# A change to a kernel

A Trainium2 kernel in raw Bass. Each change is traced through the code before it is run; then its result is given, and at the end why.

## The inputs

From the reference program:

~~~python
D_MODEL = 1024
BATCH = 1
SEQ = 1024
DEPTH = 2
MIX_WIDTH = D_MODEL
A_WIDTH = MIX_WIDTH // 2
B_WIDTH = MIX_WIDTH - A_WIDTH
A_HEADS = 4
A_V_HEAD = A_WIDTH // A_HEADS
A_QK_HEAD = A_V_HEAD // 2
B_HEAD = 64
B_Q_HEADS = B_WIDTH // B_HEAD
B_KV_HEADS = 2
B_REP = B_Q_HEADS // B_KV_HEADS
GRID_W = 64
ROPE_THETA = 10000.0
NUM_BUCKETS = 32
MAX_DISTANCE = 128
Q_BLOCK = 128
EPS = 1e-6
SPLIT_SIZES = [A_WIDTH, A_WIDTH, A_WIDTH, A_WIDTH,
               B_WIDTH, B_KV_HEADS * B_HEAD, B_KV_HEADS * B_HEAD, B_WIDTH]
IN_COLS = sum(SPLIT_SIZES)
SPLIT_POINTS = [int(v) for v in np.cumsum(SPLIT_SIZES)[:-1]]
D_MIX = D_MODEL
A_WIDTH_2 = D_MIX // 2
A_GROUPS = 8
A_GDIM = A_WIDTH_2 // A_GROUPS
CHUNK = 128
B_HEADS = 8
HEAD_DIM = (D_MIX - A_WIDTH_2) // B_HEADS
B_WIDTH_2 = B_HEADS * HEAD_DIM
IDX_HEADS = 8
IDX_DIM = HEAD_DIM
TOPK_MAX = 256
LN_EPS = 1e-5
ALPHA = (2.0 * DEPTH) ** 0.25
BETA = (8.0 * DEPTH) ** -0.25
D_IN = sum(SPLITS)
_drawn_inputs = setup_inputs
def setup_inputs(seed=0):
    out = dict(first_inputs(seed))
    for name, value in second_inputs(seed + 1).items():
        if name != "x":
            out[name + "_2"] = value
    return out
def setup_inputs(seed=0):
    import zlib
    import numpy as np
    out = dict(_drawn_inputs(seed))
    spreads = {}
    factors = {'q_norm_g': 8.0,
     'k_norm_g': 8.0,
     'v_norm_g_2': 31.692,
     'v_norm_b_2': 29.407,
     'b_spatial_2': 8.0}
    for name, (base, spread) in spreads.items():
        noise = np.random.default_rng([zlib.crc32(name.encode()), seed]).standard_normal(out[name].shape)
        drawn = base * np.exp(spread * noise) if base else spread * noise
        out[name] = __import__('jax').numpy.asarray(drawn.astype(out[name].dtype))
    for name, factor in factors.items():
        out[name] = (out[name] * factor).astype(out[name].dtype)
    return out
~~~

## The kernel

This version passes the check below. Parts that the changes do not touch are left out, as marked.

~~~python
import math
from contextlib import ExitStack
import numpy as np
import concourse.bass as bass
from concourse import mybir
ALU = mybir.AluOpType
ACT = mybir.ActivationFunctionType
F32 = mybir.dt.float32
F32R = mybir.dt.float32r
I32 = mybir.dt.int32
BF16 = mybir.dt.bfloat16
I16 = mybir.dt.int16
U16 = mybir.dt.uint16
AX = mybir.AxisListType.X
P = 128
BANK = 512
D = 1024
S = 1024
# ... lines 19 to 21 left out
DEPTH = 2
HD = 64
A_HEADS = 4
B_HEADS = 8
# ... lines 26 to 31 left out
ALPHA = (2.0 * DEPTH) ** 0.25
MASKED = -1e30
EARLY = 2
_named = {}
def unique(name):
    _named[name] = _named.get(name, 0) + 1
# ... lines 38 to 47 stand in the diff
        self.sems.append(s)
        return s
    def sems_of(self, name, n):
        return [self.sem(f"{name}{i}") for i in range(n)]
# ... lines 52 to 66 stand in the diff
        def _(sp):
            for s in Phase.stale:
                sp.sem_clear(s)
    for s in Phase.stale:
        nc.release_semaphore(s)
    Phase.stale = []
class Steps:
    def __init__(self, eng, sem):
        self.eng, self.sem, self.n = eng, sem, 0
    def __call__(self, ins):
        self.n += 1
        ins.then_inc(self.sem, 1)
        self.eng.wait_ge(self.sem, self.n)
# ... lines 80 to 99 left out
def layer_constants():
    init = [0.8 - 0.6 * math.exp(-0.3 * l) for l in range(DEPTH)]
# ... lines 102 to 106 left out
def build(nc, a, out):
    with ExitStack() as ctx:
        def sb(name, shape, dt=F32, c=ctx):
            return c.enter_context(nc.sbuf_tensor(unique(name), shape, dt))
        ps = ctx.enter_context(nc.psum_tensor("ps", [P, 8, BANK], F32))
# ... lines 112 to 114 left out
        env = dict(ps=ps, ident=ident, ones_mean=ones_mean, nhalf=nhalf, sb=sb,
                   xcur=nc.dram_tensor("xcur", [S, D], F32, kind="Internal").ap(),
                   bias_rows=nc.dram_tensor("bias_rows", [A_HEADS, 2 * S], F32, kind="Internal"),
                   bias_tiles=nc.dram_tensor("bias_tiles", [A_HEADS * P, 2 * S - P], F32, kind="Internal").ap(),
                   gates=nc.dram_tensor("gates", [2, 8, P, BANK], F32, kind="Internal").ap(),
# ... lines 120 to 129 left out
        hh, hl = both_halves(nc, hs)
        early = early_chunks(nc, a, hs, "w_in", 0, 2048)
        opening_phase(nc, a, env, a["x"], env["g_cols"][:, 0, :], hh, hl, early)
        for l in range(DEPTH):
            hs, hh, hl, early = first_layer(nc, a, env, l, hs, hh, hl, early, a["x"] if l == 0 else env["xcur"],
                                            env["xcur"])
        first.close()
        for l in range(DEPTH):
            hs, hh, hl, early = second_layer(nc, a, env, l, hs, hh, hl, early, out if l == DEPTH - 1 else env["xcur"])
        hs.close()
        clear_stale(nc)
def opening_phase(nc, a, env, x_from, gain_cols, hh, hl, early):
# ... lines 142 to 149 left out
    with ExitStack() as c:
        def sb(name, shape, dt=F32):
            return c.enter_context(nc.sbuf_tensor(unique(name), shape, dt))
# ... lines 153 to 175 left out
        with Phase(nc) as ph:
            (zeroed, made, cond_in, lam_loaded, pos_in, bias_in, kept_in, mult, copied, stored, bent, dotted, exped,
             reduced, waved, own) = [ph.sem(n) for n in (
# ... lines 179 to 181 left out
            (sums, var_ready, rstd_ready, rows_ready, turned, gained, lo_done) = [ph.sem(n) for n in (
                "sums", "var_ready", "rstd_ready", "rows_ready", "turned", "gained", "lo_done")]
            @ph.sync
            def _(sp):
                for t in range(T):
                    sp.dma_start(xt[:, t, :], x_from[t * P:(t + 1) * P, :]).then_inc(x_in[t], 16)
# ... lines 188 to 195 left out
                for e, name in enumerate(("q_norm_g", "k_norm_g")):
                    sp.dma_start(env["qk_gain"][:, :, e, :], a[name].unsqueeze(0).broadcast_to([P, DEPTH, HD])).then_inc(
                        kept_in, 16)
                for ch, (tile, sem) in enumerate(early.slots):
                    sp.dma_start(tile, early.weights(ch)).then_inc(sem, 16)
# ... lines 201 to 219 left out
            def _(act):
# ... lines 221 to 229 left out
                act.dma_start(lam_in[:, :, :, :].rearrange("p l a d -> p l (a d)"),
                              a["diff_lambda"].rearrange("l a d -> l (a d)").unsqueeze(0).broadcast_to(
                                  [P, DEPTH, 4 * HD])).then_inc(lam_loaded, 16)
                act.dma_start(consts[:, :, :],
                              a["layer_constants"].unsqueeze(0).broadcast_to([P, DEPTH, 2])).then_inc(lam_loaded, 16)
# ... lines 235 to 273 left out
            def _(dve):
# ... lines 275 to 284 left out
                def split(u):
# ... lines 286 to 288 left out
                    nc.vector.scalar_tensor_tensor(hl[:, k, dst], ps[:, u % 4, :], gain_cols[:, k:k + 1],
                                                   hh[:, k, dst].bitcast(F32), ALU.mult, ALU.subtract).then_inc(lo_done, 1)
# ... lines 291 to 305 left out
                pairs = lam_in[:, :, :, :].rearrange("p l (c two) d -> p (l c) two d", two=2)
# ... lines 307 to 325 left out
class Early:
    def __init__(self, nc, tile, weights):
        self.weights, self.tile = weights, tile
        self.slots = [(tile[:, i, :], nc.alloc_semaphore(unique("early_in"))) for i in range(EARLY)]
# ... lines 330 to 336 left out
def first_project_phase(nc, a, env, l, hh, hl, bq, bkv, aq, ak, av, cos_sin, qk_gain, early):
    ps = env["ps"]
    R = 4
    BQ, BKV, GATE_A, GATE_B, AV, AQ, AK = range(7)
# ... lines 341 to 344 left out
    gates = (GATE_A, GATE_B)
# ... lines 346 to 354 left out
    with ExitStack() as c:
        def sb(name, shape, dt=F32):
            return c.enter_context(nc.sbuf_tensor(unique(name), shape, dt))
# ... lines 358 to 379 left out
        with Phase(nc) as ph:
            w_in, ada_in = ph.sems_of("w_in", R), ph.sems_of("ada_in", 2)
            (hi_done, lo_done, bank_done, act_emptied, dve_emptied, tanh_done, gate_out, ada_used, ada_out, squared,
             summed, powed, own) = [ph.sem(n) for n in (
# ... lines 384 to 390 left out
            def _(sp):
                for ch in range(C):
# ... lines 393 to 398 left out
                    for i, gate in enumerate(gates):
                        if ch == opens(gate) + R:
                            for b in range(8):
                                sp.wait_ge(dve_emptied, dve_base[gate] + b + 1)
                                sp.dma_start(env["gates"][i, b], into[gate][:, b, :]).then_inc(gate_out, 16)
# ... lines 404 to 410 left out
            def _(act):
# ... lines 412 to 441 left out
                def square(u):
                    t, j = units[u]
                    n = items[j][1] * HD
                    sem, value = emptied_at(BQ if j == 0 else BKV, t)
                    act.wait_ge(sem, value)
# ... lines 447 to 559 left out
            def _(pe):
                for ch in range(C):
# ... lines 562 to 565 left out
                    for b in range(8):
                        if k == 0 and g >= 1:
                            sem, value = emptied_at(g - 1, b)
                            pe.wait_ge(sem, value)
# ... lines 570 to 582 left out
def heads_phase(nc, env, tag, groups, queries, group_of, y_of, bias=None, load=(), ahead=(), gating=()):
    causal = bias is not None
    ps, ident = env["ps"], env["ident"]
    QB, RING, SLOTS, NS = 4, 16, 4, 4
    NP = len(group_of)
# ... lines 588 to 601 left out
    def keys(g):
        return (query_tile(g) + 1) * P if causal else S
    def ring_at(slot):
        return sum(keys(g) for g in range(slot))
    def tiles(n):
        return QB * (half_of(n) + 1) if causal else T
    def tile_lo(n, j):
        return max(0, j - QB * half_of(n)) * P if causal else 0
    stacks = []
    for p in range(NP):
# ... lines 612 to 618 left out
    for z, (_, at) in enumerate(stacks):
# ... lines 620 to 627 left out
    rank = {e: i for i, e in enumerate([e for e in order if e[0] == "attn"])}
    moved = {e: i + 1 for i, e in enumerate([e for e in order if e[0] == "stack"])}
    last_tile = [number["attn", n, tiles(n) - 1] + 1 for n in range(NSB)]
    last_rank = [rank["attn", n, tiles(n) - 1] + 1 for n in range(NSB)]
    stack_of = {what: z for z, (what, _) in enumerate(stacks)}
    with ExitStack() as c:
        def sb(name, shape, dt=F32):
            return c.enter_context(nc.sbuf_tensor(unique(tag + name), shape, dt))
        key_st = sb("key_stack", [P, NG, 2, S], F32R)
        query_st = sb("query_stack", [P, 2, 2, S], F32R)
        vv = sb("values", [P, NG, T, P], F32R)
        pr = sb("prob", [P, ring_at(RING)])
        stg = sb("stage", [P, NG, T, 2 * HD])
        zero = sb("zero", [P, 1])
        ath = sb("attn_t_hi", [P, SLOTS, BANK], F32R)
        atl = sb("attn_t_lo", [P, SLOTS, BANK], F32R)
        nm = sb("neg_max", [P, NS])
        sums = sb("sums", [P, NS])
        rr = sb("recip", [P, NS])
        o_hi = sb("o_hi", [P, BANK])
        o_lo = sb("o_lo", [P, BANK])
        def stack(z):
            what, i = stacks[z][0]
            return key_st[:, i, :, :] if what == "k" else query_st[:, i % 2, :, :]
        def scale_of(z):
            return 1.0 if stacks[z][0][0] == "k" else HD ** -0.5
        def bank(e):
            return 4 + number[e] % 3
# ... lines 656 to 659 left out
                return ps[:, pair:pair + 2, 0:kn // 2]
            return ps[:, pair, 0:kn]
        def row_view(row, g):
            kn = keys(g)
# ... lines 664 to 670 stand in the diff
                 "th_done", "tl_done", "pv_done", "o_read", "o_sum", "y_done", "zeroed", "biased", "mixed")]
            y_in = ph.sem(tag + "y_in")
            @ph.sync
            def _(sp):
                for dst, src in load:
                    sp.dma_start(dst, src).then_inc(y_in, 16)
                for dst, src, sem in ahead:
                    sp.dma_start(dst, src).then_inc(sem, 16)
            @ph.block.scalar
            def _(act):
                def take(e):
# ... lines 682 to 690 left out
                    kk, lo = rank[e], tile_lo(e[1], e[2])
                    if kk >= SLOTS:
                        act.wait_ge(pv_done, kk - SLOTS + 1)
                    nc.scalar.activation(ath[:, kk % SLOTS, lo:], ps[:, bank(e), lo:], ACT.Copy).then_inc(th_done, 1)
                def close(n):
                    rows = slice((n % 2) * HD, (n % 2 + 1) * HD)
                    act.wait_ge(pv_done, last_rank[n])
                    if n >= 1:
                        act.wait_ge(o_sum, n)
                    nc.scalar.activation(o_hi[rows, :], ps[0:HD, 7, :], ACT.Copy).then_inc(o_read, 1)
                    if n >= 1:
                        act.wait_ge(y_done, n)
                    nc.scalar.activation(o_lo[rows, :], ps[HD:2 * HD, 7, :], ACT.Copy).then_inc(o_read, 1)
# ... lines 704 to 723 left out
            def _(dve):
                def take(e):
# ... lines 726 to 735 left out
                    if kk >= SLOTS:
                        dve.wait_ge(pv_done, kk - SLOTS + 1)
# ... lines 738 to 770 left out
            def _(pool):
                def close(n):
                    rows = slice((n % 2) * HD, (n % 2 + 1) * HD)
                    pool.wait_ge(o_read, 2 * n + 2)
                    pool.wait_ge(normed, min(QB * n + READ, NB))
                    nc.gpsimd.tensor_tensor(o_lo[rows, :], o_lo[rows, :], o_hi[rows, :], ALU.add).then_inc(o_sum, 1)
# ... lines 777 to 780 left out
                    nc.gpsimd.tensor_tensor(y, y, o_lo[rows, :], ALU.mult).then_inc(y_done, 1)
                    pool.wait_ge(y_done, n + 1)
                def gate(z):
# ... lines 784 to 786 left out
                    nc.gpsimd.tensor_tensor(y, y, total, ALU.mult).then_inc(mixed, 1)
# ... lines 788 to 799 left out
            def _(pe):
                def turn(e):
                    i = number[e]
                    if i >= 3:
# ... lines 804 to 806 left out
                        else:
                            pe.wait_ge(tl_done, rank[before] + 1)
# ... lines 809 to 825 left out
                def product(e):
# ... lines 827 to 829 left out
                    kk, lo = rank[e], tile_lo(n, j)
# ... lines 831 to 834 left out
                    if j == 0 and n >= 1:
                        pe.wait_ge(o_read, 2 * n)
                    nc.tensor.matmul(ps[:, 7, lo:], v, ath[:, kk % SLOTS, lo:], start=(j == 0), stop=False)
                    nc.tensor.matmul(ps[:, 7, lo:], v, atl[:, kk % SLOTS, lo:], start=False,
                                     stop=(j == tiles(n) - 1)).then_inc(pv_done, 1)
                def scores(g):
# ... lines 841 to 849 left out
                    w = BANK if not causal else kn // 2 if kn > BANK else max(kn, 2 * P)
# ... lines 851 to 858 left out
                for g in range(START, END + 1):
                    for e in plan.get(g - 2, []):
                        product(e)
                    if g % 2 and 0 <= g + 1 < NB:
# ... lines 863 to 868 stand in the diff
    NB, NSB = T * A_HEADS, 2 * A_HEADS
    START, END = -2, NB + 13
    plan = {g: [] for g in range(START, END + 1)}
    for h in range(A_HEADS):
# ... lines 873 to 878 left out
    rank = {e: i for i, e in enumerate([e for e in order if e[0] == "attn"])}
# ... lines 880 to 882 left out
    def multiplied_all(n):
        return rank["attn", n, T - 1] + 1
# ... lines 885 to 887 left out
    with ExitStack() as c:
        def sb(name, shape, dt=F32):
            return c.enter_context(nc.sbuf_tensor(unique("a_" + name), shape, dt))
# ... lines 891 to 909 left out
        with Phase(nc) as ph:
            (nat_hi, nat_lo, v_hi, v_lo, turned, scored, shifted, exped, inverted, ratio_done, scaled, combined,
             th_done, tl_done, pv_done, o_read, mean_done, sq4_done, var_done, pow_done, diag_done, spread, o_scaled,
             y_done) = [ph.sem("a_" + n) for n in (
# ... lines 914 to 942 left out
            def _(act):
                def take(e):
# ... lines 945 to 953 left out
                    if kk >= SLOTS:
                        act.wait_ge(pv_done, kk - SLOTS + 1)
                    nc.scalar.activation(ath[:, kk % SLOTS, :], ps[:, bank(e), :], ACT.Copy).then_inc(th_done, 1)
                def read_out(n):
                    act.wait_ge(pv_done, multiplied_all(n))
                    if n >= 2:
                        act.wait_ge(y_done, n - 1)
                    nc.scalar.activation(osb[:, n % 2, :], ps[:, 6, :], ACT.Copy, scale=gain).then_inc(o_read, 1)
                    if n >= 1:
                        act.wait_ge(mean_done, n)
                    nc.scalar.activation(osq[:, :], ps[:, 6, :], ACT.Square).then_inc(o_read, 1)
# ... lines 965 to 974 left out
                for g in range(START, END + 1):
# ... lines 976 to 982 left out
                    if i == 3 and 0 <= h < A_HEADS:
                        if h >= 2:
                            act.wait_ge(pv_done, multiplied_all(2 * (h - 2) + 1))
# ... lines 986 to 1058 left out
            def _(pool):
# ... lines 1060 to 1076 left out
                def gate(n):
# ... lines 1078 to 1081 left out
                    nc.gpsimd.tensor_tensor(y, osb[:, n % 2, :].rearrange("p (t c) -> p t c", c=P),
                                            gate_at(n), ALU.mult).then_inc(y_done, 1)
# ... lines 1084 to 1091 left out
            def _(pe):
                def turn(e):
                    i = number[e]
                    if i >= 2:
# ... lines 1096 to 1098 left out
                        else:
                            pe.wait_ge(tl_done, rank[before] + 1)
# ... lines 1101 to 1113 left out
                def product(e):
# ... lines 1115 to 1117 left out
                    kk, h = rank[e], n // 2
# ... lines 1119 to 1121 left out
                    if j == 0 and n >= 1:
                        pe.wait_ge(o_read, 2 * n)
# ... lines 1124 to 1127 left out
                    nc.tensor.matmul(ps[:, 6, :], v_l, p_h, start=False, stop=(j == T - 1)).then_inc(pv_done, 1)
# ... lines 1129 to 1143 left out
                def mean(n):
                    pe.wait_ge(o_read, 2 * n + 2)
# ... lines 1146 to 1155 left out
                for g in range(START, END + 3):
# ... lines 1157 to 1159 left out
                        scores(g)
                    if due(g, 12) is not None:
                        mean(due(g, 12))
                    if due(g, 14) is not None:
# ... lines 1164 to 1170 stand in the diff
    R, FIRST = 3, 3
    DVE_FULL = K // 2 if rms else 0
    raw, full, rows_of = free[0:R], free[R], free[R + 1:R + len(post)]
    O = len(opened)
    xt, yt, nt = late[0:4], late[4:6], late[6:8]
    with ExitStack() as c:
        def sb(name, shape, dt=F32):
            return c.enter_context(nc.sbuf_tensor(unique(name), shape, dt))
# ... lines 1179 to 1182 left out
        mv = sb("o_mv", [P, 2, T, 2])
        rstd = sb("o_rstd", [P, 2, T])
        nb = sb("o_shift", [P, 2, T])
        emits = {s: [] for s in range(T + 4)}
# ... lines 1187 to 1193 stand in the diff
                 "rows_in", "src_hi", "src_lo", "w_hi", "w_lo", "prod_done", "freed", "x_new", "normed", "rows_done",
                 "turned", "full_act", "full_dve", "out_hi", "out_lo", "own")]
            squared, var_done, root, shifted = [ph.sems_of(n, 2) for n in ("squared", "var_done", "root", "shifted")]
            part_in, mod_bias, mod_sum, mod_taken, gate_out = [ph.sem(n) for n in (
# ... lines 1198 to 1200 left out
            def raw_of(k):
                return opened[k][0] if k < O else raw[(k - O) % R]
            def pair(t):
                return ps[:, 2 * (t % 3):2 * (t % 3) + 2, :].rearrange("p b n -> p (b n)")
            def by_tile(chunk):
                return chunk.rearrange("p (t c) -> p t c", c=P)
            def stat(row, e, t):
# ... lines 1208 to 1213 stand in the diff
                    sp.dma_start(raw_of(k), w_out(k)).then_inc(w_in[(k - O) % R], 16)
                    if k == O + R - 1:
                        for line, src in zip(rows_of, post[1:]):
                            sp.dma_start(line, src).then_inc(rows_in, 16)
                        if mod is not None:
                            sp.dma_start(full, row(a["b_ada_2"][mod, 2 * D:])).then_inc(mod_bias, 16)
                if mod is not None:
                    sp.wait_ge(w_lo, K)
                    for i in range(R):
                        sp.dma_start(raw[i], env["ada_sums"][mod, :, i * D:(i + 1) * D]).then_inc(part_in, 16)
                sp.wait_ge(src_lo, K)
                for t in range(4):
                    sp.dma_start(xt[t], x_from[tokens(t), :]).then_inc(x_in[t], 16)
                if early is not None:
                    for ch, (tile, sem) in enumerate(early.slots):
                        sp.dma_start(tile, early.weights(ch)).then_inc(sem, 16)
                for t in range(T):
                    if t == 2 and mod is not None:
                        sp.wait_ge(mod_taken, 4)
                        sp.dma_start(env["gate_rows"][mod], raw[0]).then_inc(gate_out, 16)
                    sp.wait_ge(x_new, t + 1)
                    sp.dma_start(x_to[tokens(t), :], xt[t % 4]).then_inc(stored[t % 4], 16)
                    if t + 4 < T:
                        if following is not None:
                            sp.wait_ge(rows_done, t + 1)
                        sp.wait_ge(stored[t], 16)
                        sp.dma_start(xt[t], x_from[tokens(t + 4), :]).then_inc(x_in[t], 16)
                for t in range(4):
                    sp.wait_ge(stored[t], 32)
                if mod is not None:
                    sp.wait_ge(gate_out, 16)
            @ph.block.scalar
            def _(act):
# ... lines 1247 to 1266 left out
                def emit(t):
                    scale, shift = following[0], following[1]
                    act.wait_ge(turned, t + 1)
                    if t == 0 and mod is not None:
# ... lines 1271 to 1273 left out
                    for k in range(K - DVE_FULL):
                        ins = nc.scalar.activation(full[:, k * P:(k + 1) * P], ps[:, 6 + k // 4, k % 4 * P:(k % 4 + 1) * P],
                                                   ACT.Identity, scale=scale[:, k:k + 1],
                                                   bias=0.0 if shift is None else shift[:, k:k + 1])
                    ins.then_inc(full_act, 1)
                    act.wait_ge(full_act, t + 1)
                    if DVE_FULL:
# ... lines 1281 to 1289 stand in the diff
                    else:
                        act.wait_ge(w_in[(k - O) % R], 16 * ((k - O) // R + 1))
                    nc.scalar.activation(wh[:, k, :], raw_of(k), ACT.Copy).then_inc(w_hi, 1)
                for s in range(T + 4):
                    if rms:
                        if s < T:
                            square_y(s)
                        if following is not None and not centred and 1 <= s <= T:
# ... lines 1298 to 1302 left out
                    if following is not None and 1 <= s <= T:
                        norm_x(s - 1)
            @ph.block.vector
            def _(dve):
# ... lines 1307 to 1343 left out
                def emit(t):
# ... lines 1345 to 1361 left out
                    nc.vector.tensor_tensor(hl[:, :, tokens(t)], full.rearrange("p (k c) -> p k c", c=P),
                                            hh[:, :, tokens(t)].bitcast(F32), ALU.subtract).then_inc(out_lo, 1)
# ... lines 1364 to 1383 left out
                for s in range(T + 4):
# ... lines 1385 to 1398 left out
                    else:
# ... lines 1400 to 1406 left out
                        if 1 <= s <= T:
                            finish_ln(s - 1)
                            if following is not None:
# ... lines 1410 to 1417 left out
            @ph.block.gpsimd
            def _(pool):
# ... lines 1420 to 1423 left out
                for s in range(T + 1):
                    if s < T:
                        power(0, s)
                    if following is not None and s >= 1:
                        power(1, s - 1)
            @ph.block.tensor
            def _(pe):
                def multiply(t, ks):
                    for k in ks:
                        pe.wait_ge(src_lo, k + 1)
                        pe.wait_ge(w_lo, k + 1)
                        s_h, s_l = hh[:, k, tokens(t)], hl[:, k, tokens(t)]
# ... lines 1436 to 1442 left out
                def turn(t):
                    if following is None:
                        return
                    pe.wait_ge(rows_done, t + 1)
                    if t == 0 and mod is not None:
                        pe.wait_ge(mod_taken, 4)
                    if t >= 1:
                        pe.wait_ge(full_act, t)
                        if DVE_FULL:
                            pe.wait_ge(full_dve, t)
                    for k in range(K):
# ... lines 1454 to 1459 stand in the diff
                            multiply(t, [lag - t])
                if mod is not None:
                    pe.wait_ge(part_in, 16 * R)
# ... lines 1463 to 1468 left out
                for t in range(FIRST, T):
                    pe.wait_ge(freed, t - 2)
                    multiply(t, range(K // 2))
                    if t == 3 and mod is not None:
# ... lines 1473 to 1489 left out
def both_halves(nc, c):
    hh = c.enter_context(nc.sbuf_tensor(unique("hh"), [P, K, S], F32R, side="right"))
    hl = c.enter_context(nc.sbuf_tensor(unique("hl"), [P, K, S], F32R, side="right"))
    return hh, hl
def early_chunks(nc, a, c, name, l, c0):
    tile = c.enter_context(nc.sbuf_tensor(unique("w_early"), [P, EARLY, BANK], F32, side="right"))
    return Early(nc, tile, lambda ch: a[name][l, ch * P:(ch + 1) * P, c0:c0 + BANK])
def opening_rows(nc, c, w_out):
    tile = c.enter_context(nc.sbuf_tensor(unique("o_raw"), [P, 2, D], F32, side="right"))
    return [(tile[:, i, :], w_out(i), nc.alloc_semaphore(unique("opened"))) for i in range(2)]
def first_layer(nc, a, env, l, hs, hh, hl, early, x_from, x_to):
    following = ExitStack()
    with ExitStack() as outer:
        def sb(name, shape, dt=F32, c=outer):
            return c.enter_context(nc.sbuf_tensor(unique(name), shape, dt))
        aq = sb("aq", [P, T, 512])
        bq = sb("bq", [P, T, 512])
        bkv = sb("bkv", [P, T, 256])
        with ExitStack() as qs:
            ak = sb("ak", [P, T, 512], c=qs)
            av = sb("av", [P, T, 512], c=qs)
            first_project_phase(nc, a, env, l, hh, hl, bq, bkv, aq, ak, av, env["cos_sin"], env["qk_gain"][:, l],
                                early)
            hs.close()
            diff_phase(nc, env, aq, ak, av, [env["gates"][0, n] for n in range(2 * A_HEADS)],
                       env["neg_lam"][:, l:l + 1], env["g_sub"][:, l:l + 1], l == 0)
        y_b = sb("y_b", [P, 4, S])
        def w_out(k):
# ... lines 1518 to 1524 stand in the diff
                    load=[(y_b[:, n // 2, n % 2 * BANK:(n % 2 + 1) * BANK], env["gates"][1, n]) for n in range(8)],
                    ahead=opening)
        rs.close()
        if l == DEPTH - 1:
# ... lines 1529 to 1531 left out
        hh, hl = both_halves(nc, following)
        early = early_chunks(nc, a, following, *(("w_in", l + 1, 2048) if l < DEPTH - 1 else ("w_in_2", 0, 2688)))
        closing_phase(nc, a, env,
                      lambda k: aq[:, :, k * P:(k + 1) * P] if k < 4 else y_b[:, k - 4, :].rearrange("p (t c) -> p t c", c=P),
                      w_out, x_from, x_to, hh, hl,
# ... lines 1537 to 1543 stand in the diff
    R = 4
    Q_IDX, V, KEYS = range(3)
    columns = [[(2688, 512)], [(512, 512)], [(2048, 2 * HD), (3144, 2 * HD)]]
    width = [sum(n for _, n in parts) for parts in columns]
    into = {Q_IDX: [q_idx], V: [v], KEYS: [kv, k_wide]}
# ... lines 1549 to 1554 left out
    with ExitStack() as c:
        def sb(name, shape, dt=F32):
            return c.enter_context(nc.sbuf_tensor(unique(name), shape, dt))
        raw = early.ring(sb("w_raw", [P, R - EARLY, BANK]), R)
# ... lines 1559 to 1564 left out
        with Phase(nc) as ph:
            w_in = ph.sems_of("w_in", R)
            hi_done, lo_done, bank_done, act_emptied, dve_emptied, own = [ph.sem(n) for n in (
# ... lines 1568 to 1587 left out
            @ph.block.scalar
            def _(act):
                def loads_before(ch):
                    return sum(len(columns[i // K]) for i in range(ch % R, ch + 1, R) if i >= EARLY)
                for ch in range(C):
                    n = width[ch // K]
                    if ch < EARLY:
                        act.wait_ge(early.slots[ch][1], 16)
# ... lines 1596 to 1613 left out
            def _(dve):
# ... lines 1615 to 1623 left out
                def rotate_queries(t):
                    sem, value = emptied(Q_IDX, t)
                    dve.wait_ge(sem, value)
# ... lines 1627 to 1629 left out
                def statistics(t):
                    sem, value = emptied(V, t)
                    dve.wait_ge(sem, value)
# ... lines 1633 to 1663 left out
            def _(pe):
                for ch in range(C):
# ... lines 1666 to 1669 left out
                    for b in range(8):
                        if k == 0 and g >= 1:
                            sem, value = emptied(g - 1, b)
                            pe.wait_ge(sem, value)
# ... lines 1674 to 1679 left out
def select_project_phase(nc, a, env, l, hh, hl, q, kv, v, v_mean, v_rstd, bs, y, masks, mask_at, early):
    ps, rope2 = env["ps"], env["rope2"]
    R = 3
    Q, GATE_B, GATE_A, U = range(4)
# ... lines 1684 to 1686 left out
    FIRST, BITS, HALF_RANGE = TOPK // P, 16, 1 << 16
# ... lines 1688 to 1698 left out
    with ExitStack() as c:
        def sb(name, shape, dt=F32):
            return c.enter_context(nc.sbuf_tensor(unique(name), shape, dt))
# ... lines 1702 to 1728 left out
        with Phase(nc) as ph:
            w_in = ph.sems_of("w_in", R)
            (hi_done, lo_done, bank_done, emptied, tanh_done, gated, rows_in, v_ready, turned, k_turned, own, keys_ready,
             counted, judged, moved, pool_own, above, spatial_w_in, spatial_b_in, masked, mixed, weighed,
             mixed_out) = [ph.sem(n) for n in (
# ... lines 1734 to 1756 left out
            def _(act):
# ... lines 1758 to 1789 left out
                for ch in range(C):
                    if ch < EARLY:
                        act.wait_ge(early.slots[ch][1], 16)
# ... lines 1793 to 1814 left out
                for z, (p, h) in enumerate(units):
                    act.wait_ge(mixed, z + 1)
# ... lines 1817 to 1819 left out
            def _(dve):
# ... lines 1821 to 1862 left out
                for half in range(2):
                    if half:
                        dve.wait_ge(moved, 2 * BITS)
                    for j, qb in enumerate(BY_ACT):
                        last = mark(low_halves(qb, negcut[:, j:j + 1], ALU.add) if half else order_bits(qb))
                    after(last)
                    nc.vector.memset(negcut[:, :], 0.5 - HALF_RANGE / 2 if half else 0.5).then_inc(keys_ready, 1)
                    for qb in BY_DVE:
                        last = mark(low_halves(qb, column(cut, qb), ALU.subtract) if half else order_bits(qb))
                    after(last)
                    last = mark(nc.vector.memset(cut[:, 0:4], HALF_RANGE / 2 - 0.5 if half else -0.5))
# ... lines 1874 to 1886 left out
                for qb in BY_DVE:
                    last = count(qb, column(cut, qb), scores(qb), ALU.is_gt)
                after(last)
                mark(nc.vector.tensor_scalar(count_of[:, 0:4], count_of[:, 0:4], -1.0, float(TOPK), ALU.mult, ALU.add))
                last = mark(nc.vector.tensor_scalar(minus[:, 0:4], cut[:, 0:4], -1.0, None, ALU.mult))
                after(last)
                for i, qb in enumerate([3, 2, 7, 4, 6, 5]):
                    n = (qb + 1) * P
                    equal, negative = work[:, 0, 0:n], column(minus, qb)
                    rank = work[:, 0, BANK:BANK + n] if n <= BANK else rank_row[:, 0:n]
# ... lines 1897 to 1969 left out
            def _(pe):
# ... lines 1971 to 1992 left out
                for z, (p, h) in enumerate(units):
# ... lines 1994 to 1999 left out
                    mm.then_inc(mixed, 1)
def index_phase(nc, env, q_idx, k_idx, q_st, masks, mask_at, early):
# ... lines 2002 to 2004 left out
    NP = B_HEADS // 2
    with ExitStack() as c:
        def sb(name, shape, dt=F32):
            return c.enter_context(nc.sbuf_tensor(unique(name), shape, dt))
# ... lines 2009 to 2021 left out
        with Phase(nc) as ph:
            (staged, turned, ev_act, ev_dve, scaled, sc_done, relued, summed, cut, zeroed) = [
                ph.sem(n) for n in ("staged", "turned", "ev_act", "ev_dve", "scaled", "sc_done", "relued", "summed",
                                    "cut", "zeroed")]
            @ph.sync
            def _(sp):
                for ch, (tile, sem) in enumerate(early.slots):
                    sp.dma_start(tile, early.weights(ch)).then_inc(sem, 16)
# ... lines 2030 to 2078 left out
            def _(pe):
# ... lines 2080 to 2088 left out
                pe.wait_ge(ev_dve, NP + 1)
# ... lines 2090 to 2103 left out
def second_layer(nc, a, env, l, hs, hh, hl, early, x_to):
    following = ExitStack()
    with ExitStack() as outer:
        def sb(name, shape, dt=F32, c=outer):
            return c.enter_context(nc.sbuf_tensor(unique(name), shape, dt))
# ... lines 2109 to 2113 left out
        inner = outer.enter_context(ExitStack())
        q = sb("q2", [P, T, 512], c=inner)
        kv = sb("kv2", [P, T, 2 * HD], c=inner)
        masks = sb("masks", [P, mask_at(T)], c=inner)
        late = outer.enter_context(ExitStack())
        v = sb("v2", [P, T, 512], c=late)
        v_mean = sb("v_mean", [P, T], c=late)
        v_var = sb("v_var", [P, T], c=late)
        bs = sb("s_b", [P, K // 2, P], c=late)
        with ExitStack() as xs:
            q_idx = sb("q_idx", [P, T, 512], c=xs)
            k_wide = sb("k_idx", [P, T, 2 * HD], c=xs)
            index_project_phase(nc, a, env, l, hh, hl, q_idx, kv, k_wide, v, v_mean[:, :], v_var[:, :], early)
            early = early_chunks(nc, a, hs, "w_in_2", l, 1536)
            index_phase(nc, env, q_idx, k_wide[:, :, HD - B_HEADS:], q_st, masks, mask_at, early)
        select_project_phase(nc, a, env, l, hh, hl, q, kv, v, v_mean, v_var[:, :], bs, y, masks, mask_at, early)
        hs.close()
        def w_out(k):
# ... lines 2132 to 2138 stand in the diff
                    gating=[(v[:, 4 * h:4 * h + 4, p * P:(p + 1) * P], bs[:, p, :].unsqueeze(1).broadcast_to([P, 4, P]),
                             y[:, p, h * BANK:(h + 1) * BANK].rearrange("p (c t) -> p c t", t=P))
                            for p in range(4) for h in range(2)])
        rs.close()
        late.close()
        inner.close()
        last = l == DEPTH - 1
        hh, hl = both_halves(nc, following)
        early = None if last else early_chunks(nc, a, following, "w_in_2", l + 1, 2688)
        spare = sb("closing_rows", [P, 7, D])
        cols = env["mod_cols"][:, min(l + 1, DEPTH - 1), :, :]
        closing_phase(nc, a, env, lambda k: y[:, k, :].rearrange("p (t c) -> p t c", c=P), w_out, env["xcur"], x_to, hh, hl,
# ... lines 2151 to 2157 stand in the diff
        "w_spatial_2", "b_spatial_2", "w_out_2", "ln_g_2", "ln_b_2"]
_CONSTS = {"onehot": bucket_onehot, "cos_sin": rope_tables, "layer_constants": layer_constants,
           "inv_freq": inv_freq}
_LAYOUT = {"w_spatial_2": lambda v: v.transpose(0, 3, 1, 2),
           "x": lambda v: v.reshape(S, D),
           "pre_norm_g": lambda v: v.reshape(DEPTH, K, P).transpose(2, 0, 1),
# ... lines 2164 to 2167 left out
_LAYOUT["b_ada_cols"] = lambda v: v[:, :2 * D].reshape(DEPTH, 2 * K, P).transpose(2, 0, 1)
def kernel(**inputs):
# ... lines 2170 to 2174 left out
    Phase.stale = []
# ... lines 2176 to 2188 left out
~~~

## The check

Each version is built for the chip and then run in the instruction-level simulator with its race detector on. The run must end, and the outputs must be finite and agree with the reference within bounds. A version can fail by a data race, a semaphore race, a deadlock, NaN or inf, wrong values, a read of memory that it has not written, or a refusal by the build. The simulator fills memory that was never written with NaN and refuses most reads of bytes that still belong to an earlier tile.

## Change 1, to the kernel above

~~~diff
--- before.py
+++ after.py
@@ -38,10 +38,12 @@
     return name if _named[name] == 1 else f"{name}_{_named[name]}"
 class Phase:
     stale = []
-    def __init__(self, nc):
-        self.nc, self.ctx, self.sems = nc, ExitStack(), []
+    def __init__(self, nc, joins=None, open=False):
+        self.nc, self.joins, self.open = nc, joins, open
+        self.ctx = joins.ctx if joins else ExitStack()
+        self.sems = joins.sems if joins else []
     def __enter__(self):
-        self.block = self.ctx.enter_context(self.nc.Block())
+        self.block = self.joins.block if self.joins else self.ctx.enter_context(self.nc.Block())
         return self
     def sem(self, name):
         s = self.nc.alloc_semaphore(unique(name))
@@ -52,15 +54,22 @@
     def sync(self, program):
         @self.block.sync
         def _(sp):
-            for s in Phase.stale:
-                sp.sem_clear(s)
+            if not self.joins:
+                for s in Phase.stale:
+                    sp.sem_clear(s)
             program(sp)
     def __exit__(self, *exc):
+        if self.open and exc[0] is None:
+            return
         self.ctx.close()
         if exc[0] is None:
             for s in Phase.stale:
                 self.nc.release_semaphore(s)
             Phase.stale = self.sems
+class Seam:
+    def __init__(self, ph, pv_done, products, o_read, y_done, pairs, mixed, gates):
+        self.ph, self.pv_done, self.products, self.o_read = ph, pv_done, products, o_read
+        self.y_done, self.pairs, self.mixed, self.gates = y_done, pairs, mixed, gates
 def clear_stale(nc):
     with nc.Block() as block:
         @block.sync
@@ -664,7 +673,7 @@
             return row.rearrange("p (b n) -> p b n", b=2) if kn > BANK else row
         def prob(g):
             return pr[:, ring_at(g % RING):ring_at(g % RING) + keys(g)]
-        with Phase(nc) as ph:
+        with Phase(nc, open=True) as ph:
             (staged, turned, stk_hi, stk_lo, v_hi, v_lo, scored, shifted, exped, recip, normed, th_done, tl_done,
              pv_done, o_read, o_sum, y_done, zeroed, biased, mixed) = [ph.sem(tag + n) for n in (
                  "staged", "turned", "stk_hi", "stk_lo", "v_hi", "v_lo", "scored", "shifted", "exped", "recip", "normed",
@@ -863,6 +872,7 @@
                         scores(g + 1)
                     for e in plan[g]:
                         turn(e)
+        return Seam(ph, pv_done, len(rank), o_read, y_done, NP, mixed, len(gating))
 def diff_phase(nc, env, aq, ak, av, gate_tiles, neg_lam, gain, first):
     ps, ident = env["ps"], env["ident"]
     QB, ROWS0, ROWS1, SLOTS, NS, NS0 = 4, 10, 3, 4, 4, 16
@@ -1164,7 +1174,7 @@
                         widen(due(g, 14))
                     for e in plan.get(g, []):
                         turn(e)
-def closing_phase(nc, a, env, source, w_out, x_from, x_to, hh, hl, late, free, post, following, opened, early, mod):
+def closing_phase(nc, a, env, source, w_out, x_from, x_to, hh, hl, late, free, post, following, opened, early, mod, seam):
     ps, ident = env["ps"], env["ident"]
     rms = post[0] == "rms"
     centred = following is not None and following[2]
@@ -1187,7 +1197,7 @@
         if following is not None:
             for t in range(T):
                 emits[t + 2].append(t)
-        with Phase(nc) as ph:
+        with Phase(nc, joins=seam.ph) as ph:
             w_in, x_in, stored = ph.sems_of("w_in", R), ph.sems_of("x_in", 4), ph.sems_of("stored", 4)
             (rows_in, src_hi, src_lo, w_hi, w_lo, prod_done, freed, x_new, normed, rows_done, turned, full_act,
              full_dve, out_hi, out_lo, own) = [ph.sem(n) for n in (
@@ -1208,6 +1218,7 @@
                 return row[:, e, t:t + 1]
             @ph.sync
             def _(sp):
+                sp.wait_ge(seam.pv_done, seam.products)
                 for k in range(O, K):
                     if k >= O + R:
                         sp.wait_ge(w_lo, k - R + 1)
@@ -1281,9 +1292,13 @@
                         act.wait_ge(full_dve, t + 1)
                     nc.scalar.activation(hh[:, :, tokens(t)], full.rearrange("p (k c) -> p k c", c=P),
                                          ACT.Copy).then_inc(out_hi, 1)
+                act.wait_ge(seam.pv_done, seam.products)
+                act.wait_ge(seam.mixed, seam.gates)
                 for k in range(K):
                     if k == K - O:
                         act.wait_ge(w_lo, O)
+                    if k == 1:
+                        act.wait_ge(seam.y_done, 4 * seam.pairs)
                     nc.scalar.activation(by_tile(hh[:, k, :]), source(k), ACT.Copy).then_inc(src_hi, 1)
                     if k < O:
                         act.wait_ge(opened[k][1], 16)
@@ -1454,6 +1469,7 @@
                         mm = nc.tensor.transpose(ps[:, 6 + k // 4, k % 4 * P:(k % 4 + 1) * P],
                                                  nt[t % 2][:, k * P:(k + 1) * P], ident[:, :])
                     mm.then_inc(turned, 1)
+                pe.wait_ge(seam.o_read, 8 * seam.pairs)
                 for lag in range(K + FIRST - 1):
                     for t in range(FIRST):
                         if 0 <= lag - t < K:
@@ -1518,7 +1534,7 @@
             return a["w_out"][l, k * P:(k + 1) * P, :]
         rs = ExitStack()
         opening = opening_rows(nc, rs, w_out)
-        heads_phase(nc, env, "b_", [(bkv[:, :, i * HD:(i + 1) * HD], bkv[:, :, P + i * HD:P + (i + 1) * HD])
+        seam = heads_phase(nc, env, "b_", [(bkv[:, :, i * HD:(i + 1) * HD], bkv[:, :, P + i * HD:P + (i + 1) * HD])
                                     for i in range(2)],
                     lambda p: bq[:, :, p * P:(p + 1) * P], [0, 0, 1, 1],
                     lambda h, half: y_b[(h % 2) * HD:(h % 2 + 1) * HD, h // 2, half * BANK:(half + 1) * BANK],
@@ -1537,7 +1553,7 @@
                       late=rows_of_1024(aq, y_b), free=rows_of_1024(bq, bkv),
                       post=("rms", row(a["post_norm_g"][l])), following=(scale, shift, centred),
                       opened=[(tile, sem) for tile, _, sem in opening], early=early,
-                      mod=0 if l == DEPTH - 1 else None)
+                      mod=0 if l == DEPTH - 1 else None, seam=seam)
     return following, hh, hl, early
 def index_project_phase(nc, a, env, l, hh, hl, q_idx, kv, k_wide, v, v_mean, v_var, early):
     ps = env["ps"]
@@ -2132,7 +2148,7 @@
             return a["w_out_2"][l, k * P:(k + 1) * P, :]
         rs = ExitStack()
         opening = opening_rows(nc, rs, w_out)
-        heads_phase(nc, env, "x_", [(kv[:, :, 0:HD], kv[:, :, HD:2 * HD])],
+        seam = heads_phase(nc, env, "x_", [(kv[:, :, 0:HD], kv[:, :, HD:2 * HD])],
                     lambda p: q[:, :, p * P:(p + 1) * P], [0] * (B_HEADS // 2),
                     lambda h, half: y[(h % 2) * HD:(h % 2 + 1) * HD, 4 + h // 2, half * BANK:(half + 1) * BANK],
                     bias=lambda qb: masks[:, mask_at(qb):mask_at(qb + 1)], ahead=opening,
@@ -2151,7 +2167,7 @@
                       late=rows_of_1024(y), free=rows_of_1024(spare),
                       post=("ln", row(a["ln_g_2"][l]), row(a["ln_b_2"][l]), env["gate_rows"][l]),
                       following=None if last else (cols[:, 1, :], cols[:, 0, :], True),
-                      opened=[(tile, sem) for tile, _, sem in opening], early=early, mod=None if last else l + 1)
+                      opened=[(tile, sem) for tile, _, sem in opening], early=early, mod=None if last else l + 1, seam=seam)
     return following, hh, hl, early
 _INS = ["x", "rel_bias", "pre_norm_g", "w_in", "diff_lambda", "diff_subln_g", "q_norm_g", "k_norm_g", "w_out",
         "post_norm_g", "c_2", "positions_2", "w_ada_2", "b_ada_2", "w_in_2", "v_norm_g_2", "v_norm_b_2",
~~~

### Trace

1. Hunks in order.
- `Phase` gains `joins` and `open`. A joining phase shares the block, context and semaphore list; an open one returns early from `__exit__`. The stale clears are skipped in a joining `sync`. `Seam` carries semaphores and counts.
- `heads_phase` opens its phase and returns a `Seam`.
- `closing_phase` joins it. SP waits `pv_done`. ACT waits `pv_done` and `mixed`, then `y_done` at `k == 1`. PE waits `o_read`.
- Both layers pass `seam` through.
So the barrier between attention and closing goes away. SBUF freed by heads is reallocated while its last instructions may still run.

2. Semaphore life. Heads enters with `joins=None`, so its SP program clears `Phase.stale`, the previous phase's list. Its exit returns before `self.ctx.close()` and leaves `Phase.stale` alone. Closing appends to the same list through `self.sems = joins.sems`. Its exit closes the shared context, releases the old stale list and sets `Phase.stale = self.sems`, which covers both halves. Is anything cleared twice, or while awaited? The joining `sync` skips the clear under `if not self.joins`, so no clear falls inside the merged block. The lists hold about 21 heads semaphores and 40 closing ones; with a neighbouring phase and the early ones this is under the 256 on the core, of which some are reserved.

3. Two functions are now registered per engine in one block. The printed lines do not show how `Block` treats a second registration, and the Trainium skill does not say. No fault can be derived from it.

4. Counts. B_HEADS is 8 with two halves, so there are 16 closes, and NP = `len(group_of)` = 4. `close(n)` on ACT increments `o_read` twice: 32 = `8 * seam.pairs`. Pool's `then_inc(y_done, 1)` runs once per n, confirmed by `pool.wait_ge(y_done, n + 1)`: 16 = `4 * seam.pairs`. `pv_done` rises once per product, and `rank` has one entry per product, so `len(rank)` is the final value. `mixed` rises once per gate: 8 in the second layer, 0 in the first, where the wait passes at once. All are reachable.

5. Deadlock? Pool's last close needs `o_read` 32, from ACT, and `normed`, from Pool itself, both from heads programs placed before any closing code. PE's wait for `o_read` 32 needs only ACT's closes, which come before ACT's new waits. SP's wait needs PE's heads products. No cycle.

6. PSUM. Closing products for t = 0, 1, 2 write banks 0 to 5 through `pair(t)`; bank 7 is used by later transposes. Bank 7's last readers are ACT's two copies, closed by `pe.wait_ge(seam.o_read, 8 * seam.pairs)`. Banks 4 to 6 held transposes read into `ath` and `atl`, which the products consume. Score banks were read before the probabilities could be transposed. The waits inside `product` are partly left out, but `pv_done` at its final value needs both halves.

7. First layer SBUF. Is a heads buffer overwritten too early? After `pv_done`, PE has finished with the key, query, value, probability and attention tiles: the Trainium skill's TensorE page says matmuls start and complete in program order. Only `o_hi` and `o_lo` stay alive, read by Pool.
- Below the heads tiles stand at least 16 + 16 + 8 + 16 KiB = 57344 bytes. `o_hi` sits 131124 bytes further, so at 188468 or above.
- With about 208 KiB usable (the Trainium skill's SBUF page), `hh` occupies the top 32 KiB, from 180224. Row k = 0 ends at 184320.
- So row 0 cannot touch `o_hi`. Rows from 1 on follow the `y_done` wait.
- Source 0 is `aq`, finished in an earlier phase; `y_b` is read from k = 4.

8. First layer DMA. `raw` and `full` are rows of `bq`, and `rows_of` are rows of `bkv`. SP writes them after `pv_done`, when the queries and values have been consumed. `xt` over `aq` waits `src_lo` K, and so do the early chunks. The opened rows lie under `hh` rows 6 and 7, closed by `act.wait_ge(w_lo, O)` at k = 6.

9. Second layer. `v` and `bs` are read by Pool's gating and lie under the tiles that closing allocates. `closing_rows` takes 28 KiB from where `q2` began: 16 KiB of q, 4 KiB of kv, then masks. `raw` stays inside q, so SP's `pv_done` wait is enough. ACT's first writes that can reach `v` follow `mixed`. Source 0 is `y[:, 0, :]`, gated, also behind `mixed`.

10. Does `hh[:, 0, :]` meet `o_hi` or `o_lo` here? Below them:
- y, 32768 if it is [P, 8, S];
- q, kv, masks, v, statistics and bs, about 57408 if all 36 mask blocks are kept;
- heads tiles before `o_hi`, about 86068.
The sum is about 176244 plus the constants. Row 0 is [180224, 184320). If the constants and any unseen tile hold under about 8 KiB, Pool's last addition or product would read bytes that ACT writes at k = 0, before the `y_done` wait. If they hold more, row 0 is clear. The allocations at lines 112 to 129 and 2109 to 2113 are left out, so neither can be shown. The place of the gates in Pool's loop is left out too, so `mixed` cannot be counted on to cover the last close.

11. DVE writes `hl` and the low weight half after `src_hi` and `w_hi`. `hl[:, 0, :]` begins at 147456, over probability storage, already consumed. `hl` ends at 180224, and its upper rows follow `src_hi` counts beyond 1, so they follow `y_done`. Statistics tiles are written much later.

12. Weighing. Counts, clears, PSUM and the first layer close. The riskiest new access is ACT's write of `hh[:, 0, :]` in the second layer against Pool's reads of `o_hi` and `o_lo`. The line `act.wait_ge(seam.y_done, 4 * seam.pairs)` closes every row but that one, and row 0 depends on unseen allocations. No printed line shows a collision, so a pass is forecast, with a data race as the likeliest failure.

Verdict before the run: it passes the check (chance of passing: 62 in 100).

### Result

The version failed with a data race.

~~~text
RaceCondition: Single-core race (core 0)
WRITE(hh_4) without proper synchronization with prior op WRITE(x_o_hi) which is Activation instruction #1895, but this WRITE is only synchronized with Activation instructions through #1894.
Prior Instruction I-24574 : ACT Activation wait:S[x_o_sum]>=15 out=[dt.float32@x_o_hi_set+32768:[[512, 64], [1, 512]]] in=[dt.float32@ps_set+3584:[[4096, 64], [1, 512]], 0, 1, 0] func=ActivationFunctionType.Copy  update:S[x_o_read]++1
Current Instruction I-26706 : ACT Activation wait:S[x_mixed]>=8 out=[dt.float32r@hh_4_set:[[8192, 128], [1, 1024]]] in=[dt.float32@y2_set:[[8192, 128], [1, 1024]], 0, 1, 0] func=ActivationFunctionType.Copy  update:S[src_hi_3]++1
~~~

## Trying a fix

Step 10 found the overlap: ACT's `hh_4` row at k = 0 reaches `x_o_hi`. The message pairs it with the last copy (#1895, `x_o_sum`>=15); `x_mixed`>=8 covers only #1894. Every row needs `y_done` 16 first, since Pool's last close waits for `o_read` 32.

~~~diff
--- before.py
+++ after.py
@@ -1295,9 +1295,8 @@
                 act.wait_ge(seam.pv_done, seam.products)
                 act.wait_ge(seam.mixed, seam.gates)
+                act.wait_ge(seam.y_done, 4 * seam.pairs)
                 for k in range(K):
                     if k == K - O:
                         act.wait_ge(w_lo, O)
-                    if k == 1:
-                        act.wait_ge(seam.y_done, 4 * seam.pairs)
                     nc.scalar.activation(by_tile(hh[:, k, :]), source(k), ACT.Copy).then_inc(src_hi, 1)
                     if k < O:
~~~

The count 16 follows Pool's last product, which follows both of ACT's last copies, so row 0 is ordered after every use of `o_hi` and `o_lo`. Pool's closes precede its closing code and need nothing from after the new wait, so no cycle arises. No tile is added. The remaining risk is a closing write by DVE in left-out lines that precedes `src_hi`, or another overlap that this race hid. Chance of passing: 80 in 100.

The patched version passed the check.

The run confirms that moving `y_done` ahead of k = 0 cures the race; the patched version was not run on a chip. The patch gives up row 0's overlap with Pool's last closes, in the first layer too, where step 7 shows row 0 clear. "Step 10 found the overlap" says too much: the step left the overlap open, and the message settles it. "Every row" is too wide: rows over `o_hi` or `o_lo` need it, and so does row k = 7, whose source Pool's last close writes. "The last copy" is the last into `o_hi`; one into `o_lo` follows. "Covers only #1894" names `x_mixed`, a guess: the message credits no wait.

## Why change 1 failed

The rule, from the message: a write by ScalarE needs a synchronized path from an earlier write to the same bytes, even on one engine. The passing kernel ended the heads phase before closing began.

ScalarE's queue is strict FIFO, so the named pair alone may do no harm. But Pool's last sum still reads those bytes unprotected; a chip could compute wrong sums (not run).

The trace in hindsight. Step 10 reached the place and step 12 let it go: "No printed line shows a collision". Its sum recounts correctly: 32768 + 57408 + 86068 = 176244. Row 0 is [180224, 184320). `o_hi` and `o_lo` together span 4096 bytes, so with all 36 mask blocks kept, as the step supposes, they reach 180340, inside row 0, even with no constants. `o_hi` itself meets it for any extra between 1933 and 8075 bytes. So the step's own sizes already pointed to an overlap, and only about 8 KiB of further tiles would have escaped it. Assuming that escape was the unchecked step.

Step 10 also weighed only Pool's reads. The message names ScalarE's own `nc.scalar.activation(o_hi[rows, :], ps[0:HD, 7, :], ACT.Copy)`, whose increment is `o_read`, which ScalarE waits on in no printed line before k = 0.

Step 10's doubt about `mixed` was right. Step 7's first-layer figure, 57344 + 131124 = 188468, also holds: as a lower bound it falls in `hh` row 2, so the tiles lie there or higher, behind the `y_done` wait that the failing version already had. Step 2's "no clear falls inside the merged block" is too wide: the SP program of heads clears the previous phase's list there. No printed wait in the block is on that list, so this played no part in the failure.

To carry over. When a change joins two phases so that freed SBUF is reused without the phase boundary, add up where the last live tiles fall under the new ones, and give every overlapping first write a synchronized path from the last readers and the last writer, its own engine included.
